# A change to a kernel

A Trainium2 kernel in raw Bass. Each change is traced through the code before it is run; then its result is given, and at the end why.

## The inputs

From the reference program:

~~~python
D_MODEL = 2048
BATCH = 1
SEQ = 512
DEPTH = 1
Q_BLOCK = 128
HEAD_WIDTH = 128
MLA_HEADS = (D_MODEL // 2) // HEAD_WIDTH
MLA_NOPE_DIM = 128
MLA_ROPE_DIM = 64
MLA_V_DIM = 128
MLA_QK_DIM = MLA_NOPE_DIM + MLA_ROPE_DIM
MLA_Q_RANK = 768
MLA_KV_RANK = 512
MLA_WIDTH = MLA_HEADS * MLA_V_DIM
FOX_HEADS = (D_MODEL // 2) // HEAD_WIDTH
FOX_HEAD_DIM = HEAD_WIDTH
FOX_WIDTH = FOX_HEADS * FOX_HEAD_DIM
D_MIX = MLA_WIDTH + FOX_WIDTH
ROPE_THETA = 10000.0
NORM_EPS = 1e-6
IN_SPLITS = (MLA_Q_RANK, MLA_KV_RANK, MLA_ROPE_DIM, MLA_WIDTH,
             FOX_WIDTH, FOX_WIDTH, FOX_WIDTH, FOX_HEADS, FOX_WIDTH)
D_IN = (MLA_Q_RANK + MLA_KV_RANK + MLA_ROPE_DIM + MLA_WIDTH
        + 4 * FOX_WIDTH + FOX_HEADS)
D_MIX_2 = D_MODEL
RMS_EPS = 1e-6
NEG_INF = -1e30
TINY = 1e-30
WIDTH_A = D_MIX_2 // 2
HEAD_DIM_A = 128
N_HEADS_A = WIDTH_A // HEAD_DIM_A
N_KV_A = 2
GROUP_A = N_HEADS_A // N_KV_A
KV_A = N_KV_A * HEAD_DIM_A
CMP_BLOCK = 32
CMP_STRIDE = 16
CMP_HIDDEN = 256
def setup_inputs(seed=0):
    out = dict(first_inputs(seed))
    for name, value in second_inputs(seed + 1).items():
        if name != "x":
            out[name + "_2"] = value
    return out
def setup_inputs(seed=0):
    import zlib
    import numpy as np
    out = dict(_drawn_inputs(seed))
    spreads = {}
    factors = {'g_q_latent': 8.0,
     'g_kv_latent': 7.053,
     'g_post': 4.019,
     'cmp_k_w1_2': 3.95,
     'cmp_k_w2_2': 3.97,
     'cmp_k_pos_2': 8.0,
     'cmp_v_pos_2': 6.965,
     'sinks_2': 27.795,
     'norm_g_2': 8.0,
     'final_g_2': 32.801}
    for name, (base, spread) in spreads.items():
        noise = np.random.default_rng([zlib.crc32(name.encode()), seed]).standard_normal(out[name].shape)
        drawn = base * np.exp(spread * noise) if base else spread * noise
        out[name] = __import__('jax').numpy.asarray(drawn.astype(out[name].dtype))
    for name, factor in factors.items():
        out[name] = (out[name] * factor).astype(out[name].dtype)
    return out
~~~

## The kernel

This version passes the check below. Parts that the changes do not touch are left out, as marked.

~~~python
import math
from contextlib import ExitStack
import concourse.bass as bass
from concourse import mybir
import numpy as np
F32 = mybir.dt.float32
F32R = mybir.dt.float32r
BF16 = mybir.dt.bfloat16
I32 = mybir.dt.int32
ALU = mybir.AluOpType
ACT = mybir.ActivationFunctionType
AX = mybir.AxisListType
S = 512
P = 128
NQ = S // P
D = 2048
KT = D // P
QR_T, KV_T = 6, 4
NHEAD = 8
NPAIR = 8
NCMP, JB = 31, 32
EPS = 1e-6
NEG = -1e30
SLOTS = 4
LEAD = 2
U_MISC = 0
U_FOX = 2
U_GATE = U_FOX + 8 * NHEAD
U_LAT = U_GATE + 16
U_MLA = U_LAT + 20
U_OUT1 = U_MLA + 32
U_CMPIN = U_OUT1 + 32
U_KV = U_CMPIN + 8
U_GA = U_KV + 16
# ... lines 35 to 37 left out
U_A = U_W2 + 3
U_KVB = U_A + 4 * (NHEAD - 1)
U_B = U_KVB + 4
U_OUT2 = U_B + 4 * NPAIR
U_END = U_OUT2 + 32
N_MISC = 0
N_FOX = 1
N_GATE = N_FOX + 4 * NHEAD
N_LAT = N_GATE + 8
N_MLA = N_LAT + 10
N_OUT1 = N_MLA + 28
N_CMPIN = N_OUT1 + 16
N_KV = N_CMPIN + 4
N_GA = N_KV + 8
N_A = N_GA + 1
N_KVB = N_A + 16
N_B = N_KVB + 2
N_OUT2 = N_B + 16
A_FOX, A_MLA, A_A = 0, 8, 16
ROW = [0, 128, 384, 768]
COL = [0, 512, 896, 1152]
CAUSAL = 1280
WROW = [0, 128, 384, 640]
WCOL = [0, 256, 512, 768]
BANDED = 896
EARLY = [0, 1, 2, 3, 4, 5, 8, 9, 6, 12, 13, 14, 15, 10, 11, 7]
NATURAL = list(range(KT))
X_PARTS = [0, 2, 4, 8, 12, KT]
POOL_TILES = 6
MLA_TILES = [6, 4, 4, 3, 3, 6, 4, 4]
FIRST_BANK = {2: 0, 3: 1, 4: 2}
SC_FOX, SC_MLA, SC_A, SC_B = 128 ** -0.5, 192 ** -0.5, 128 ** -0.5, 64 ** -0.5
class At:
    def __init__(self, base, lap=0, per=0):
        self.base, self.lap, self.per = base, lap, per
    def __call__(self, more=0):
        return self.base + more + self.lap * self.per if self.per else self.base + more
    def on(self, more):
        return At(self.base + more, self.lap, self.per)
    def slot(self):
        assert self.per % SLOTS == 0
        return self.base % SLOTS
    def round(self):
        r = self.base // SLOTS
        return r + self.lap * (self.per // SLOTS) if self.per else r
def build(nc, t):
    ctx = ExitStack()
    with ctx:
        _build(nc, t, ctx)
def _build(nc, d, ctx):
# ... lines 88 to 90 left out
    def place(name, shape, dtype=F32, offset=None):
        size = int(np.prod(shape[1:])) * (2 if dtype == BF16 else 4)
        if offset is None:
            offset = at["next"]
            at["next"] = offset + -(-size // 32) * 32
        at[name] = offset
        assert offset + size <= base + arena, (name, offset + size - base - arena)
        return nc.alloc_sbuf_tensor_at(name, shape, dtype, offset=offset)
# ... lines 99 to 104 left out
    rb = place("rb", [P, S])
    y = place("y", [P, S])
    yv = place("yv", [P, S])
    e_t = place("e_t", [P, S])
    gate = place("gate", [P, S])
# ... lines 110 to 112 left out
    ident = place("ident", [P, P])
    ones = place("ones", [P, P])
# ... lines 115 to 119 left out
    nm = place("nm", [P, 16])
    nms = place("nms", [P, 16])
    lsum = place("lsum", [P, 16])
    rinv = place("rinv", [P, 16])
    nsink = place("nsink", [P, 16])
    stage = at["next"]
    acc = place("acc", [P, S], offset=at["prob"])
# ... lines 127 to 129 left out
    def pair(name, shape, offset=None):
        size = 4 * int(np.prod(shape[1:]))
        if offset is None:
            offset = at["next"]
            at["next"] = offset + 2 * size
        return (place(name + "_h", shape, F32R, offset), place(name + "_l", shape, F32R, offset + size))
# ... lines 136 to 172 left out
    def group_kv(g, where):
        return {n: pair(f"{n}{g}", [P, S] if n[0] == "k" else [P, NQ, P], where + 4096 * i)
                for i, n in enumerate(("ks", "kw", "vs", "vw"))}
# ... lines 176 to 191 left out
    xr2 = [place("xr20", [P, S], offset=kv0), place("xr21", [P, S], offset=kv0 + 2048)]
# ... lines 193 to 198 left out
    def c(name, j=0, w=1):
        return cvec[:, cv[name][0] + j:cv[name][0] + j + w]
    def bank(name):
        return ctx.enter_context(nc.psum_tensor(name, [P, S], F32))
    sb = [bank(f"scores{i}") for i in range(4)]
    pj = [bank(f"strip{i}") for i in range(2)]
    po, px = bank("outputs"), bank("odds")
    def sem(name):
        return ctx.enter_context(nc.semaphore(name))
    raw_full = [sem(f"raw_full{s}") for s in range(SLOTS)]
    w_hi, w_lo, w_used = sem("w_hi"), sem("w_lo"), sem("w_used")
# ... lines 210 to 212 left out
    acc_ready, sum_done, ms_done, rs_done, rb_done = (sem("acc_ready"), sem("sum_done"), sem("ms_done"),
                                                      sem("rs_done"), sem("rb_done"))
    y_done, ev_act, r_done = sem("y_done"), sem("ev_act"), sem("r_done")
# ... lines 216 to 220 left out
                                                          sem("ptc_done"), sem("ptc_hi"), sem("ptc_lo"))
    red, tab, lfs, lft, cumd, selc = sem("red"), sem("tab"), sem("lfs"), sem("lft"), sem("cumd"), sem("selc")
    krd, lat_act, cumh = sem("krd"), sem("lat_act"), sem("cumh")
    xn_in, xn_done, xn_out, x_back = sem("xn_in"), sem("xn_done"), sem("xn_out"), sem("x_back")
    xn_in2 = sem("xn_in2")
    gad, hact, hdve, hpe, fin, stored = sem("gad"), sem("hact"), sem("hdve"), sem("hpe"), sem("fin"), sem("stored")
    blk_made, blk_hi, blk_lo, hid_turned = sem("blk_made"), sem("blk_hi"), sem("blk_lo"), sem("hid_turned")
    prescaled, fin_pool = sem("prescaled"), sem("fin_pool")
    scaled = sem("scaled")
    block = ctx.enter_context(nc.Block())
    @block.sync
    def _(sp):
        sp.dma_start(cvec[:, :n], d["cvec"]).then_inc(cvec_in, 16)
        def x_part(i):
            tiles = slice(X_PARTS[i], X_PARTS[i + 1])
            sp.dma_start(o[:, tiles, :], d["xt"][:, tiles, :]).then_inc(x_in[i], 16)
        def first_unit(u):
            sp.dma_start(raw[u][:, :], d["w"][u, :, :]).then_inc(raw_full[u], 16)
        first_unit(0)
        x_part(0)
        first_unit(1)
        x_part(1)
        x_part(2)
        first_unit(2)
        x_part(3)
        first_unit(3)
        x_part(4)
        for dst, name in ((ident, "ident"), (ones, "ones"), (identb, "identb"), (maskd, "maskd"), (maskw, "maskw"),
                          (maskc, "maskc")):
            sp.dma_start(dst[:, :], d[name]).then_inc(consts_in, 16)
        with sp.Fori(1, U_END // SLOTS) as r:
            for s in range(SLOTS):
                sp.wait_ge(w_lo, r * SLOTS + (s + 1 - SLOTS))
                sp.dma_start(raw[s][:, :], d["w"][bass.ds(r * SLOTS + s, 1), :, :].rearrange("a p n -> p (a n)"))\
                  .then_inc(raw_full[s], 16)
        for u in range(U_END // SLOTS * SLOTS, U_END):
            sp.wait_ge(w_lo, u + 1 - SLOTS)
            sp.dma_start(raw[u % SLOTS][:, :], d["w"][u, :, :]).then_inc(raw_full[u % SLOTS], 16)
        by_dve = by_pool = 0
        for i in range(KT):
            if i % 8 in (1, 4, 7):
                by_pool += 1
                sp.wait_ge(fin_pool, by_pool)
                j = by_pool - 1
            else:
                by_dve += 1
                sp.wait_ge(fin, by_dve)
                j = POOL_TILES + by_dve - 1
            sp.dma_start(d["out"][:, j, :], o[:, j, :]).then_inc(stored, 16)
        sp.wait_ge(stored, 16 * KT)
    @block.gpsimd
    def _(g):
        g.dma_start(posi[:, :], d["pos"]).then_inc(pos_in, 16)
        g.memset(acc[:, :], 0.0)
        for j in range(KT):
            g.drain()
            g.wait_ge(sq_done, j + 1)
            g.tensor_tensor(acc[:, :], acc[:, :], sq[j % 2][:, :], ALU.add).then_inc(sq_used, 1)
        g.drain()
        g.nop().then_inc(acc_ready, 1)
        g.wait_ge(x_lo, KT)
        g.dma_start(sel[:, :, :], d["sel"]).then_inc(tri_in, 16)
        g.dma_start(trif[:, :], d["tri"]).then_inc(tri_in, 16)
        g.wait_ge(o_done, 16)
        for j, w in ((0, 4), (4, 4), (8, 4), (12, 2)):
            g.dma_start(x_again[0][:, j:j + w, :], d["xt"][:, j:j + w, :]).then_inc(x_back, 16)
        g.dma_start(x_again[1][:, :, :], d["xt"][:, 14:16, :]).then_inc(x_back, 16)
        g.wait_ge(x_back, 16 * 5)
        for j in range(KT):
            g.wait_ge(scaled, j + 1)
            g.tensor_tensor(o[:, j, :], o[:, j, :], again[j][0][:, again[j][1], :], ALU.add).then_inc(xn_done, 1)
            if j % 4 == 3:
                g.wait_ge(xn_done, j + 1)
                g.dma_start(d["xn"][:, j - 3:j + 1, :], o[:, j - 3:j + 1, :]).then_inc(xn_out, 16)
        g.dma_start(cos2[:, :], d["cos_a"]).then_inc(tab2_in, 16)
        g.dma_start(sin2[:, :], d["sin_a"]).then_inc(tab2_in, 16)
        g.wait_ge(r_done, N_KVB)
        g.dma_start(cos2[:, :], d["cos_b"]).then_inc(tab2_in, 16)
        g.dma_start(sin2[:, :], d["sin_b"]).then_inc(tab2_in, 16)
        g.wait_ge(o_done, 32)
        for j in range(2):
            g.dma_start(xr2[j][:, :], d["xn"][:, j, :]).then_inc(xn_in if j == 0 else xn_in2, 16)
        with g.Fori(0, KT // 2 - 1) as i:
            for j in range(2):
                g.wait_ge(y_done, N_OUT2 + 1 + j + i * 2)
                g.dma_start(xr2[j][:, :], d["xn"][:, bass.ds(2 * i + 2 + j, 1), :].rearrange("p a n -> p (a n)"))\
                 .then_inc(xn_in if j == 0 else xn_in2, 16)
        g.wait_ge(prescaled, POOL_TILES)
        g.wait_ge(rb_done, 6)
        for j in range(POOL_TILES):
            g.tensor_tensor(o[:, j, :], o[:, j, :], rb[:, :], ALU.mult).then_inc(fin_pool, 1)
    def three(pe, out, ah, al, bh, bl, first, last, shared=False):
        pe.matmul(out, ah, bh, start=first, stop=False, skip_group_check=shared)
        pe.matmul(out, ah, bl, start=False, stop=False, skip_group_check=shared)
        return pe.matmul(out, al, bh, start=False, stop=last, skip_group_check=shared)
    def unit(pe, u, tiles, out, first, last, operand=(xh, xl), ready=None, free=None):
        s = u.slot()
        pe.wait_ge(w_lo, u(1))
        if free is not None:
            pe.wait_ge(y_done, free)
        for i, (a, b) in enumerate(tiles):
            if ready is not None:
                pe.wait_ge(ready[0], ready[1] + b + 1)
            cols = slice(128 * a, 128 * a + 128)
            ins = three(pe, out, wh[s][:, cols], wl[s][:, cols], operand[0][:, b, :], operand[1][:, b, :],
                        first and i == 0, last and i == len(tiles) - 1)
        ins.then_inc(w_used, 1)
    def half(pe, u, n_at, h, free, ready=None, into=None):
        unit(pe, u, [(i, 8 * h + i) for i in range(8)], (into or pj[n_at % 2])[:, :], h == 0, h == 1,
             ready=ready, free=free if h == 0 else None)
    def scores(pe, a, terms, last_a=None):
        for t in range(NQ):
            keys = slice(0, P * (t + 1))
            mine = slice(P * t, P * t + P)
            out = sb[t][:, keys]
            for qq, kk in terms:
                three(pe, out, qq[0][:, mine], qq[1][:, mine], kk[0][:, keys], kk[1][:, keys], True, False)
            yield t, out, mine, keys
    def causal(pe, t, a):
        pe.matmul(sb[t][:, P * t:P * t + P], identb[:, :], maskd[:, :], start=False, stop=True).then_inc(s_done, 1)
    def pe_scores(pe, a, terms, forget=False, stacked=None, masks=NQ):
        for t, out, mine, keys in scores(pe, a, terms):
            if stacked is not None:
                pe.matmul(out, stacked[:, mine], kr[0][:, keys], start=False, stop=False)
                pe.matmul(out, stacked[:, mine], kr[1][:, keys], start=False, stop=False)
            if forget:
                pe.matmul(out, selr[:, :], cum[:, keys], start=False, stop=False)
            if t % masks == masks - 1:
                for done in range(t + 1 - masks, t + 1):
                    causal(pe, done, a)
    def pe_turn(pe, a):
        pe.wait_ge(p_norm, a + 1)
        for t in range(NQ):
            for w in range(t, NQ):
                ins = pe.transpose(sb[t][:, P * (w - t):P * (w - t) + P], prob[:, ROW[w] + P * t:ROW[w] + P * t + P],
                                   ident[:, :])
            ins.then_inc(pt_done, 1)
    def pe_out(pe, a, vv, first=True, last=True, outs_done=None):
        if first and outs_done is not None:
            pe.wait_ge(o_done, outs_done)
        for t in range(NQ):
            pe.wait_ge(pt_lo, 4 * a + t + 1)
            cols = slice(COL[t], COL[t] + S - P * t)
            ins = three(pe, po[:, P * t:S], vv[0][:, t, :], vv[1][:, t, :], pth[:, cols], ptl[:, cols],
                        first and t == 0, last and t == NQ - 1)
        if last:
            ins.then_inc(pv_done, 1)
    def pe_turn_v(pe, strip, into=px):
        pe.wait_ge(y_done, strip)
        pe.wait_ge(r_done, strip - 1)
        for t in range(NQ):
            ins = pe.transpose(into[:, P * t:P * t + P], yv[:, P * t:P * t + P], ident[:, :])
        ins.then_inc(vt_done, 1)
    def pe_together(pe, u, n_at, steps, count, order=NATURAL, strips=(0, 1), squares=None):
        for j in steps:
            pe.wait_ge(x_lo, count + j + 1)
            for s in strips:
                at_ = At(u + 2 * (j // 8) + s)
                if j % 8 == 0:
                    pe.wait_ge(w_lo, at_(1))
                if j == 0 and n_at + s >= 2:
                    pe.wait_ge(y_done, n_at + s - 1)
                cols = slice(P * (j % 8), P * (j % 8) + P)
                ins = three(pe, pj[(n_at + s) % 2][:, :], wh[at_.slot()][:, cols], wl[at_.slot()][:, cols],
                            xh[:, order[j], :], xl[:, order[j], :], j == 0, j == KT - 1)
                if j % 8 == 7:
                    ins.then_inc(w_used, 1)
            if squares is not None:
                pe.wait_ge(sq_done, squares + j + 1)
                pe.matmul(px[:, :], ones[:, :], sq[j % 2][:, :], start=j == 0, stop=j == KT - 1).then_inc(sq_used, 1)
    def pe_sum(pe, i):
        pe.wait_ge(acc_ready, i + 1)
        pe.matmul(px[:, :], ones[:, :], acc[:, :], start=True, stop=True).then_inc(sum_done, 1)
    @block.tensor
    def _(pe):
        pe_together(pe, U_MISC, N_MISC, range(KT), 0)
        pe.wait_ge(consts_in, 16 * 6)
        pe_sum(pe, 0)
        half(pe, At(U_FOX + 2), N_FOX + 1, 0, None, into=sb[0])
        half(pe, At(U_FOX + 3), N_FOX + 1, 1, None, into=sb[0])
        half(pe, At(U_FOX + 4), N_FOX + 2, 0, None, into=sb[1])
        pe.wait_ge(lfs, 1)
        for t in range(NQ):
# ... lines 404 to 414 left out
        half(pe, At(U_FOX + 7), N_FOX + 3, 1, None)
        def fox(h, u, n_, last):
            for s in range(8):
                if s == 0:
                    pe.wait_ge(r_done, n_(-1))
                    pe.wait_ge(selc, h + 1)
                    pe_scores(pe, h, [(q, k)], forget=True)
# ... lines 422 to 454 left out
        def pe_mla_scores(a, qq, kk, part):
            pe_scores(pe, a, [(qq, kk)], stacked=qr[part])
        def mla(p, u, n_, steps):
# ... lines 458 to 471 left out
            pe_out(pe, a, va, outs_done=a)
            pe.wait_ge(r_done, n_(-1))
            pe_mla_scores(a + 1, qb, kb, 1)
            if not steps:
# ... lines 476 to 484 left out
            else:
                pe_together(pe, U_OUT1, N_OUT1, range(8, 13), 2 * KT - 6, EARLY)
                pe.wait_ge(r_done, n_(0))
            pe_out(pe, a + 1, vb, outs_done=a + 1)
        n0 = At(N_MLA)
        for s in range(8):
            if s == 1:
                pe.wait_ge(ms_done, 2)
                pe_sum(pe, 2)
            if s == 5:
                pe_turn_v(pe, n0(3))
            mla_unit(s, At(U_MLA), n0, True)
        with pe.Fori(0, 3) as p:
            mla(p, At(U_MLA + 8, p, 8), At(N_MLA + 7, p, 7), True)
        mla(3, At(U_OUT1), At(N_OUT1), False)
        pe_together(pe, U_OUT1, N_OUT1, range(13, KT), 2 * KT - 6, EARLY)
        with pe.Fori(0, KT // 2 - 1) as i:
            for s in range(4):
                half(pe, At(U_OUT1 + 4 + s, i, 4), N_OUT1 + s // 2, s % 2, N_OUT1 + 1 + s // 2 + i * 2)
        pe_sum(pe, 3)
        pe_together(pe, U_CMPIN, N_CMPIN, range(KT), 3 * KT - 6, squares=KT)
        for s in range(4, 8):
            half(pe, At(U_CMPIN + s), N_CMPIN + s // 2, s % 2, None, into=sb[s // 2 - 2])
        with pe.Fori(0, 2) as i:
            for s in range(4):
                half(pe, At(U_KV + s, i, 4), N_KV + s // 2, s % 2, N_KV - 1 + s // 2 + i * 2)
        for s in range(8):
            half(pe, At(U_KV + 8 + s), N_KV + 4 + s // 2, s % 2, N_KV + 3 + s // 2)
            if s in (2, 4, 6):
# ... lines 514 to 518 left out
        def turn_hidden(which):
            pe.wait_ge(gad, which + 1)
            for m in range(2):
                ins = pe.transpose(sb[2 + which][:, 64 * m:64 * m + 64], hid[:, P * m:P * m + P], ident[0:64, 0:64])
            ins.then_inc(hid_turned, 1)
        for which in range(2):
            pe.wait_ge(blk_lo, 2 * which + 2)
            for i in range(8):
                u = At(U_W1 + 8 * which + i)
                pe.wait_ge(w_lo, u(1))
                for a in range(4):
                    j = 4 * i + a
                    cols = slice(256 * a, 256 * a + 256)
                    ins = three(pe, sb[which][0:64, 0:256], blkp[which][0][:, j, :], blkp[which][1][:, j, :],
                                wh[u.slot()][:, cols], wl[u.slot()][:, cols], j == 0, j == JB - 1)
                ins.then_inc(w_used, 1)
                if which and i == 1:
                    turn_hidden(0)
# ... lines 537 to 541 left out
        pe.wait_ge(w_lo, u(1))
        pe.wait_ge(r_done, N_A)
        for which in range(2):
            for m in range(2):
# ... lines 546 to 614 left out
        def b_pair(p, u, n_, steps):
            a = 2 * NHEAD + 16
            pe.wait_ge(r_done, n_(-1))
            b_scores(p)
            if steps:
# ... lines 620 to 644 left out
                                pth[:, cols], ptl[:, cols], hh == 0 and t == 0, hh == 1 and t == NQ - 1, True)
            ins.then_inc(pv_done, 1)
        with pe.Fori(0, NPAIR - 1) as p:
            b_pair(p, At(U_B + 4, p, 4), At(N_B + 2, p, 2), True)
        b_pair(NPAIR - 1, At(U_OUT2), At(N_OUT2), False)
        pe_together(pe, U_OUT2, N_OUT2, range(15, KT), 4 * KT - 6)
        with pe.Fori(0, KT // 2 - 1) as i:
            for s in range(4):
                half(pe, At(U_OUT2 + 4 + s, i, 4), N_OUT2 + s // 2, s % 2, N_OUT2 + 1 + s // 2 + i * 2)
        pe_sum(pe, 4)
    def act_hi(a, u, cols=1024):
        s = u.slot()
        a.wait_ge(raw_full[s], (u.round() + 1) * 16)
        if u.per or u.base >= SLOTS:
            a.wait_ge(w_used, u(1 - SLOTS))
        a.activation(wh[s][:, :cols], raw[s][:, :cols], ACT.Copy).then_inc(w_hi, 1)
    def act_part(a, n_, dst, src):
        a.wait_ge(y_done, n_ + 1)
        a.activation(dst, src, ACT.Copy).then_inc(ev_act, 1)
    def act_part_v(a, turned, dst, src=px):
        a.wait_ge(vt_done, turned)
        a.activation(dst, src[:, :].rearrange("p (t d) -> p t d", t=NQ), ACT.Copy).then_inc(ev_act, 1)
    def act_gate(a, n_, src):
        a.wait_ge(y_done, n_ + 1)
        a.activation(e_t[:, :], src, ACT.Tanh, scale=0.5).then_inc(ev_act, 1)
    def act_exps(a, i, scale):
        a.wait_ge(nm_done, i + 1)
        for t in range(NQ):
            w = P * (t + 1)
            a.activation(prob[:, ROW[t]:ROW[t] + w], sb[t][:, 0:w], ACT.Exp, bias=nms[:, t:t + 1], scale=scale,
                         accum_out=lsum[:, t:t + 1]).then_inc(p_exp, 1)
    def act_turned(a, i):
        for t in range(NQ):
            a.wait_ge(pt_done, 4 * i + t + 1)
            w = S - P * t
            a.activation(pth[:, COL[t]:COL[t] + w], sb[t][:, 0:w], ACT.Copy).then_inc(pt_hi, 1)
    def act_rms(a, i):
        a.wait_ge(ms_done, i + 1)
        a.activation(nrt[:, :], nrm[:, :], ACT.Ln)
        a.drain()
        a.activation(nrt[:, :], nrt[:, :], ACT.Exp, scale=-0.5).then_inc(rs_done, 1)
    @block.scalar
    def _(a):
        a.wait_ge(cvec_in, 16)
        a.activation(nms[:, 0:1], c("invf"), ACT.Copy)
        act_hi(a, At(0))
        act_hi(a, At(1))
        for j in range(KT):
            if j in X_PARTS:
                a.wait_ge(x_in[X_PARTS.index(j)], 16)
            a.activation(xh[:, j, :], o[:, j, :], ACT.Copy, scale=c("g_pre", j)).then_inc(x_hi, 1)
            if j >= 2:
                a.wait_ge(sq_used, j - 1)
# ... lines 698 to 704 left out
        act_rms(a, 0)
        a.wait_ge(y_done, 1)
        a.activation(kr[0][0:64, :], y[0:64, :], ACT.Copy)
        a.activation(kr[0][64:128, :], y[0:64, :], ACT.Copy).then_inc(ev_act, 1)
        act_hi(a, At(7))
        act_part(a, N_FOX, q[0][:, :], y[:, :])
# ... lines 711 to 718 left out
        a.wait_ge(cumd, 1)
        a.activation(cum[0:64, :], px[0:64, :], ACT.Copy, scale=1.0 / SC_FOX).then_inc(cumh, 1)
        act_hi(a, At(9))
        a.wait_ge(krd, 1)
        def act_sel(i, reg):
            a.activation(selr[:, :], sel[:, reg, :].rearrange("p a n -> p (a n)") if not isinstance(reg, int)
                         else sel[:, reg, :], ACT.Copy).then_inc(selc, 1)
        act_sel(0, 0)
        act_hi(a, At(10))
# ... lines 728 to 758 left out
        def two_strips(u, evac):
            act_hi(a, u.on(2))
            act_hi(a, u.on(3))
            evac(0)
            act_hi(a, u.on(4))
            act_hi(a, u.on(5))
            evac(1)
        with a.Fori(0, 2) as i:
            two_strips(At(U_GATE + 8, i, 4), lambda j: act_gate(a, N_GATE + 4 + j + i * 2, y[:, :]))
        def lat_square(n_, src):
            a.wait_ge(y_done, n_ + 1)
            a.activation(e_t[:, :], src, ACT.Square).then_inc(ev_act, 1)
        def lat_hi(tiles):
            for j in tiles:
                g_ = c("g_q", j) if j < QR_T else c("g_kv", j - QR_T)
                a.activation(xh[:, j, :], lat[:, j, :], ACT.Copy, scale=g_).then_inc(x_hi, 1)
# ... lines 775 to 788 left out
        def mla_evacs(n_, k_):
            if k_ in (2, 6):
                return
            if k_ == 3:
                a.wait_ge(y_done, n_(3) + 1)
                a.activation(qr[0][0:64, :], y[0:64, :], ACT.Copy)
                a.activation(qr[1][64:128, :], y[64:128, :], ACT.Copy).then_inc(ev_act, 1)
                return
            dst = {0: qa, 1: ka, 4: qb, 5: kb}[k_]
            act_part(a, n_(k_), dst[0][:, :], (yv if k_ == 4 else y)[:, :])
        def mla_hi(u, s):
            m = (s + LEAD) % 8
            act_hi(a, u.on(s + LEAD), 1024 if m < 2 else 128 * MLA_TILES[m])
# ... lines 802 to 815 left out
        def out_hi(tiles):
            for j in tiles:
                a.activation(xh[:, j, :], o[:, j, :], ACT.Copy).then_inc(x_hi, 1)
# ... lines 819 to 857 left out
        mla(3, At(U_OUT1), At(N_OUT1), False)
        out_hi(EARLY[13:15])
        a.wait_ge(o_done, 16)
        out_hi(EARLY[15:])
        def out_square(n_, src):
            a.wait_ge(y_done, n_ + 1)
            a.activation(e_t[:, :], src, ACT.Square).then_inc(ev_act, 1)
        for j in range(2):
            act_hi(a, At(U_OUT1 + 4 + j))
        for j in range(2):
            out_square(N_OUT1 + j, o[:, j, :])
        with a.Fori(0, KT // 2 - 1) as i:
            two_strips(At(U_OUT1 + 4, i, 4), lambda j: out_square(
                N_OUT1 + 2 + j + i * 2, o[:, bass.ds(2 * i + 2 + j, 1), :].rearrange("p a n -> p (a n)")))
        act_hi(a, At(U_CMPIN + 2))
        act_hi(a, At(U_CMPIN + 3))
        act_rms(a, 3)
        for j in range(KT):
            a.wait_ge(xn_done, j + 1)
            a.activation(xh[:, j, :], o[:, j, :], ACT.Copy, scale=c("g_2", j)).then_inc(x_hi, 1)
            if j >= 2:
                a.wait_ge(sq_used, KT + j - 1)
            a.activation(sq[j % 2][:, :], o[:, j, :], ACT.Square).then_inc(sq_done, 1)
            if j in (11, 13):
                act_hi(a, At(U_CMPIN + (j - 3) // 2))
        act_hi(a, At(U_CMPIN + 6))
# ... lines 884 to 887 left out
        def kv_loop(base, nbase, first_turn):
            for g_ in range(2):
                def evac(j):
                    n_ = nbase + 2 * g_ + j
                    if first_turn is None:
                        blocks_hi(2 * g_ + j)
                        act_part(a, n_, kvg[g_][("ks", "kw")[j]][0][:, :], y[:, :])
                    else:
                        act_part_v(a, first_turn + 2 * g_ + j, kvg[g_][("vs", "vw")[j]][0][:, :, :])
                two_strips(At(base + 4 * g_), evac)
        def blocks_hi(i):
            a.wait_ge(blk_made, i + 1)
            a.activation(blkp[i // 2][0][:, 16 * (i % 2):16 * (i % 2) + 16, :], blk[:, :, :], ACT.Copy).then_inc(blk_hi, 1)
        kv_loop(U_KV, N_KV, None)
        kv_loop(U_KV + 8, N_KV + 4, 17)
# ... lines 903 to 905 left out
        a.activation(gat[:, :, :], px[:, :].rearrange("p (t d) -> p t d", t=NQ)[:, :, 0:24], ACT.Tanh,
                     scale=0.5).then_inc(ev_act, 1)
        def hidden_hi(which):
            a.wait_ge(hid_turned, which + 1)
            a.activation(hidp[0][:, which, :, :], sb[2 + which][:, 0:P].rearrange("p (m c) -> p m c", m=2), ACT.Copy,
                         scale=0.5).then_inc(hact, 1)
# ... lines 912 to 1008 left out
        for j in range(2):
            out_square(N_OUT2 + j, o[:, j, :])
        with a.Fori(0, KT // 2 - 2) as i:
            two_strips(At(U_OUT2 + 4, i, 4), lambda j: out_square(
                N_OUT2 + 2 + j + i * 2, o[:, bass.ds(2 * i + 2 + j, 1), :].rearrange("p a n -> p (a n)")))
        for j in range(POOL_TILES):
            a.activation(o[:, j, :], o[:, j, :], ACT.Copy, scale=c("g_fin", j)).then_inc(prescaled, 1)
        act_hi(a, At(U_END - 2))
        act_hi(a, At(U_END - 1))
        for j in range(2):
            out_square(N_OUT2 + 14 + j, o[:, 14 + j, :])
        act_rms(a, 5)
    def lo(v_, u, cols=1024):
        s = u.slot()
        v_.wait_ge(w_hi, u(1))
        v_.tensor_tensor(wl[s][:, :cols], raw[s][:, :cols], wh[s][:, :cols].bitcast(F32), ALU.subtract)\
          .then_inc(w_lo, 1)
    def take(v_, n_, bank_, used, times, dst):
        v_.drain()
        v_.wait_ge(w_used, used)
        src = pj[bank_] if isinstance(bank_, int) else bank_
        v_.tensor_tensor(dst, src[:, :], times[:, :], ALU.mult).then_inc(y_done, 1)
    def take_rope(v_, bank_, used, cos_, sin_, half_, dst, rows=P, bump=True):
        v_.drain()
        v_.wait_ge(w_used, used)
        src = pj[bank_] if isinstance(bank_, int) else bank_
        for p0 in range(0, rows, 2 * half_):
            a_, b_ = slice(p0, p0 + half_), slice(p0 + half_, p0 + 2 * half_)
            v_.tensor_tensor(e_t[a_, :], src[b_, :], sin_[a_, :], ALU.mult)
            v_.tensor_tensor(e_t[b_, :], src[a_, :], sin_[b_, :], ALU.mult)
        v_.tensor_tensor(dst, src[0:rows, :], cos_[0:rows, :], ALU.mult)
        v_.drain()
        v_.tensor_tensor(dst, dst, e_t[0:rows, :], ALU.add).then_inc(y_done, 1)
    def rest(v_, n_, dst, src, hi):
        v_.drain()
        v_.wait_ge(ev_act, n_ + 1)
        v_.tensor_tensor(dst, src, hi.bitcast(F32), ALU.subtract).then_inc(r_done, 1)
    def rest_y(v_, n_, pr):
        rest(v_, n_, pr[1][:, :], y[:, :], pr[0][:, :])
    def rest_v(v_, n_, pr, src=px):
        rest(v_, n_, pr[1][:, :, :], src[:, :].rearrange("p (t d) -> p t d", t=NQ), pr[0][:, :, :])
    def silu(v_, n_, dst):
        v_.drain()
        v_.wait_ge(ev_act, n_ + 1)
        v_.scalar_tensor_tensor(dst, e_t[:, :], 1.0, y[:, :], ALU.add, ALU.mult).then_inc(r_done, 1)
    def maxima(v_, i, scale):
        v_.drain()
        for t in range(NQ):
            v_.wait_ge(s_done, 4 * i + t + 1)
            v_.tensor_reduce(nm[:, t:t + 1], sb[t][:, 0:P * (t + 1)], AX.X, ALU.max, negate=True)
        v_.drain()
        v_.tensor_scalar(nms[:, 0:4], nm[:, 0:4], scale, None, ALU.mult).then_inc(nm_done, 1)
    def divide(v_, i, times=None):
        v_.drain()
        v_.wait_ge(p_exp, 4 * i + 4)
        v_.reciprocal(rinv[:, 0:4], lsum[:, 0:4])
        v_.drain()
        if times is not None:
            v_.tensor_tensor(rinv[:, 0:4], rinv[:, 0:4], times, ALU.mult)
            v_.drain()
        for t in range(NQ):
            cols = slice(ROW[t], ROW[t] + P * (t + 1))
            ins = v_.tensor_scalar(prob[:, cols], prob[:, cols], rinv[:, t:t + 1], None, ALU.mult)
        ins.then_inc(p_norm, 1)
    def turned(v_, i):
        for t in range(NQ):
            v_.wait_ge(pt_hi, 4 * i + t + 1)
            w = S - P * t
            cols = slice(COL[t], COL[t] + w)
            v_.tensor_tensor(ptl[:, cols], sb[t][:, 0:w], pth[:, cols].bitcast(F32), ALU.subtract)\
              .then_inc(pt_lo, 1)
    def head_out(v_, i, dst, by):
        v_.drain()
        v_.wait_ge(pv_done, i + 1)
        v_.scalar_tensor_tensor(dst, po[:, :], 0.5, by, ALU.mult, ALU.mult).then_inc(o_done, 1)
    def o_at(reg):
        if isinstance(reg, int):
            return o[:, reg, :]
        return o[:, bass.ds(reg, 1), :].rearrange("p a n -> p (a n)")
    def rms_ms(v_, i, width):
        v_.drain()
        if i == 4:
            v_.wait_ge(sq_used, 2 * KT)
        else:
            v_.wait_ge(sum_done, i + 1 if i < 4 else 5)
        v_.tensor_scalar(nrm[:, :], px[:, :], 1.0 / width, EPS, ALU.mult, ALU.add).then_inc(ms_done, 1)
    def rms_rb(v_, i, dst):
        v_.drain()
        v_.wait_ge(rs_done, i + 1)
        v_.tensor_tensor(e_t[:, :], nrt[:, :], nrt[:, :], ALU.mult)
        v_.drain()
        v_.scalar_tensor_tensor(e_t[:, :], e_t[:, :], -0.5, nrm[:, :], ALU.mult, ALU.mult)
        v_.drain()
        v_.scalar_tensor_tensor(dst[:, :], e_t[:, :], 1.5, nrt[:, :], ALU.add, ALU.mult).then_inc(rb_done, 1)
        v_.drain()
    @block.vector
    def _(v_):
        v_.wait_ge(cvec_in, 16)
        v_.wait_ge(pos_in, 16)
        def angles():
            v_.tensor_copy(ang[0][:, :], posi[:, :])
            v_.drain()
            v_.tensor_scalar(ang[0][:, :], ang[0][:, :], c("invf"), None, ALU.mult)
            v_.drain()
            v_.tensor_scalar(ang[1][:, :], ang[0][:, :], 1.0 / (2 * math.pi), 12582912.0, ALU.mult, ALU.add)
            v_.drain()
            v_.tensor_scalar(ang[1][:, :], ang[1][:, :], -12582912.0, None, ALU.add)
        def reduce_angles():
            c1 = 6.28125
            c2 = float(np.float32(np.round((2 * math.pi - c1) * 2 ** 20) / 2 ** 20))
            c3 = 2 * math.pi - c1 - c2
            for part in (c1, c2, c3):
                v_.drain()
                v_.scalar_tensor_tensor(ang[0][:, :], ang[1][:, :], -part, ang[0][:, :], ALU.mult, ALU.add)
        def both_angles():
            pi = 3.1415925
            v_.drain()
            v_.tensor_scalar(ang[2][:, :], ang[0][:, :], math.pi / 2, None, ALU.add)
            v_.drain()
            v_.tensor_scalar(ang[1][:, :], ang[2][:, :], math.pi, -2 * math.pi, ALU.is_gt, ALU.mult)
            v_.tensor_scalar(ang[0][:, :], ang[0][:, :], pi, -pi, ALU.min, ALU.max)
            v_.drain()
            v_.tensor_tensor(ang[2][:, :], ang[2][:, :], ang[1][:, :], ALU.add)
            v_.drain()
            v_.tensor_scalar(ang[2][:, :], ang[2][:, :], pi, -pi, ALU.min, ALU.max).then_inc(tab, 1)
# ... lines 1134 to 1136 left out
        def x_rest(j, src, g_, count):
            v_.wait_ge(x_hi, count + j + 1)
            if g_ is None:
                v_.tensor_tensor(xl[:, j, :], src, xh[:, j, :].bitcast(F32), ALU.subtract).then_inc(x_lo, 1)
            else:
                v_.scalar_tensor_tensor(xl[:, j, :], src, g_, xh[:, j, :].bitcast(F32), ALU.mult, ALU.subtract)\
                  .then_inc(x_lo, 1)
# ... lines 1144 to 1234 left out
        def two_strips(u, evac):
            lo(v_, u.on(2))
            lo(v_, u.on(3))
            evac(0, u(2))
            lo(v_, u.on(4))
            lo(v_, u.on(5))
            evac(1, u(4))
        with v_.Fori(0, 2) as i:
            def evac(j, used):
                take(v_, None, (N_GATE + j) % 2, used, rb, y[:, :])
                silu(v_, N_GATE + 4 + j + i * 2, o_at(4 + j + i * 2))
# ... lines 1246 to 1248 left out
        def lat_evac(n_, into):
            v_.drain()
            v_.wait_ge(ev_act, n_ + 1)
            v_.tensor_tensor(into[:, :], into[:, :], e_t[:, :], ALU.add).then_inc(r_done, 1)
        for first, laps, into in ((0, 3, acc), (3, 1, sq[0])):
            with v_.Fori(first, first + laps) as i:
                def evac(j, used):
                    take(v_, None, (N_LAT + j) % 2, used, rb,
                         lat[:, bass.ds(i * 2 + j, 1), :].rearrange("p a n -> p (a n)"))
                    lat_evac(N_LAT + j + i * 2, into)
                two_strips(At(U_LAT, i, 4), evac)
        v_.drain().then_inc(acc_ready, 1)
        def lat_lo(tiles):
            for j in tiles:
                x_rest(j, lat[:, j, :], c("g_q", j) if j < QR_T else c("g_kv", j - QR_T), KT)
# ... lines 1264 to 1276 left out
        def mla_lo(u, s):
            m = (s + LEAD) % 8
            lo(v_, u.on(s + LEAD), 1024 if m < 2 else 128 * MLA_TILES[m])
        def mla_take(k_, used, first=False):
            from_ = sb[FIRST_BANK[k_]] if first and k_ in FIRST_BANK else k_ % 2
            if k_ == 3:
                take_rope(v_, from_, used, cosq, sinq, 32, y[:, :])
            else:
                take(v_, None, from_, used, rq if k_ in (0, 4) else rkv,
                     yv[:, :] if k_ in (2, 4, 6) else y[:, :])
        dst = {0: qa, 1: ka, 4: qb, 5: kb}
        def rest_of(n_, k_):
            if k_ == 3:
                v_.drain()
                v_.wait_ge(ev_act, n_(3) + 1)
                v_.tensor_tensor(qr[0][64:128, :], y[0:64, :], qr[0][0:64, :].bitcast(F32), ALU.subtract)
                v_.tensor_tensor(qr[1][0:64, :], y[64:128, :], qr[1][64:128, :].bitcast(F32), ALU.subtract)\
                  .then_inc(r_done, 1)
                return
            rest(v_, n_(k_), dst[k_][1][:, :], (yv if k_ == 4 else y)[:, :], dst[k_][0][:, :])
# ... lines 1297 to 1314 left out
        def out_lo(steps_):
            for j in steps_:
                v_.wait_ge(x_hi, 2 * KT - 6 + j + 1)
                v_.tensor_tensor(xl[:, EARLY[j], :], o[:, EARLY[j], :], xh[:, EARLY[j], :].bitcast(F32), ALU.subtract)\
                  .then_inc(x_lo, 1)
# ... lines 1320 to 1367 left out
        with v_.Fori(0, 3) as p:
            mla(p, At(U_MLA + 8, p, 8), At(N_MLA + 7, p, 7), True)
        mla(3, At(U_OUT1), At(N_OUT1), False)
        out_lo(range(13, KT))
        v_.memset(acc[:, :], 0.0)
        def add_square(n_):
            v_.drain()
            v_.wait_ge(ev_act, n_)
            v_.tensor_tensor(acc[:, :], acc[:, :], e_t[:, :], ALU.add).then_inc(r_done, 1)
        def out1(first, i):
            def evac(j, used):
                v_.drain()
                v_.wait_ge(w_used, used)
                v_.tensor_copy(o_at(first + j + i * 2), pj[(N_OUT1 + j) % 2][:, :]).then_inc(y_done, 1)
                add_square(N_OUT1 + 1 + first + j + i * 2)
            return evac
        for j in range(2):
            lo(v_, At(U_OUT1 + 4 + j))
        for j in range(2):
            out1(0, 0)(j, U_OUT1 + 3 + j)
        with v_.Fori(0, KT // 2 - 1) as i:
            two_strips(At(U_OUT1 + 4, i, 4), out1(2, i))
        v_.drain().then_inc(acc_ready, 1)
        lo(v_, At(U_CMPIN + 2))
        rms_ms(v_, 3, D)
        lo(v_, At(U_CMPIN + 3))
        rms_rb(v_, 3, rb)
        def scale_tile(j):
            v_.scalar_tensor_tensor(o[:, j, :], o[:, j, :], c("g_post", j), rb[:, :], ALU.mult, ALU.mult)\
              .then_inc(scaled, 1)
        for j in range(3):
            scale_tile(j)
        for j in range(KT):
            if j + 3 < KT:
                scale_tile(j + 3)
            x_rest(j, o[:, j, :], c("g_2", j), 3 * KT - 6)
            if j in (12, 14):
                lo(v_, At(U_CMPIN + j // 2 - 2))
# ... lines 1406 to 1412 left out
        def take_cmp(j, used):
            b = (N_CMPIN + j) % 2 if j < 2 else sb[j - 2]
            if j < 2:
                take_rope(v_, b, used, cos2, sin2, 64, cmp_in[0][:, j, :])
            else:
                take(v_, None, b, used, rb, cmp_in[1][:, j - 2, :])
            v_.drain().then_inc(r_done, 1)
        take_cmp(0, U_CMPIN + 3)
        take_cmp(1, U_CMPIN + 4)
# ... lines 1422 to 1427 left out
        def blocks(i):
            pos = c("pos_v" if i // 2 else "pos_k", 0, 32)
            jh = i % 2
            v_.drain()
            for g_ in range(2):
                src = cmp_in[i // 2][:, g_, :].rearrange("p (c j) -> p c j", j=16)
                ins = v_.tensor_tensor(blk[:, :, 32 * g_:32 * g_ + NCMP],
                                       src[:, jh:jh + NCMP, :].rearrange("p c j -> p j c"),
                                       pos[:, 16 * jh:16 * jh + 16].unsqueeze(2).to_broadcast([P, 16, NCMP]), ALU.add)
            ins.then_inc(blk_made, 1)
        def blocks_lo(i):
            v_.drain()
            v_.wait_ge(blk_hi, i + 1)
            half_ = slice(16 * (i % 2), 16 * (i % 2) + 16)
            v_.tensor_tensor(blkp[i // 2][1][:, half_, :], blk[:, :, :], blkp[i // 2][0][:, half_, :].bitcast(F32),
                             ALU.subtract).then_inc(blk_lo, 1)
        for g_ in range(2):
            def evac(j, used):
                blocks(2 * g_ + j)
                take_rope(v_, (N_KV + j) % 2, used, cos2, sin2, 64, y[:, :])
                blocks_lo(2 * g_ + j)
                rest_y(v_, N_KV + 2 * g_ + j - 4, kvg[g_][("ks", "kw")[j]])
            two_strips(At(U_KV + 4 * g_), evac)
        for g_ in range(2):
            def evac(j, used):
                take(v_, None, (N_KV + j) % 2, used, rb, yv[:, :])
                rest_v(v_, N_KV + 4 + 2 * g_ + j - 4, kvg[g_][("vs", "vw")[j]])
# ... lines 1455 to 1460 left out
        def hidden_lo(which):
            v_.drain()
            v_.wait_ge(hact, 2 * which + 2)
            v_.scalar_tensor_tensor(hidp[1][:, which, :, :], sb[2 + which][:, 0:P].rearrange("p (m c) -> p m c", m=2),
                                    0.5, hidp[0][:, which, :, :].bitcast(F32), ALU.mult, ALU.subtract).then_inc(hdve, 1)
# ... lines 1466 to 1492 left out
            def gate_of(branch):
                return gat[:, :, bass.ds(h * 3 + branch, 1)].rearrange("p t a -> p (t a)")
# ... lines 1495 to 1615 left out
        v_.memset(acc[:, :], 0.0)
        def out2(first, i):
            def evac(j, used):
                v_.drain()
                v_.wait_ge(xn_in if j == 0 else xn_in2, 16 * (first // 2 + 1) + i * 16)
                v_.wait_ge(w_used, used)
                v_.tensor_tensor(o_at(first + j + i * 2), pj[(N_OUT2 + j) % 2][:, :], xr2[j][:, :], ALU.add)\
                  .then_inc(y_done, 1)
                add_square(N_OUT2 + 1 - 4 + first + j + i * 2)
            return evac
        for j in range(2):
            lo(v_, At(U_OUT2 + 4 + j))
        for j in range(2):
            out2(0, 0)(j, U_OUT2 + 3 + j)
        with v_.Fori(0, KT // 2 - 2) as i:
            two_strips(At(U_OUT2 + 4, i, 4), out2(2, i))
        lo(v_, At(U_END - 2))
        lo(v_, At(U_END - 1))
        out2(14, 0)(0, U_END - 2)
        out2(14, 0)(1, U_END)
        v_.drain().then_inc(acc_ready, 1)
        rms_ms(v_, 5, D)
        rms_rb(v_, 5, rb)
        for j in range(POOL_TILES, KT):
            v_.scalar_tensor_tensor(o[:, j, :], o[:, j, :], c("g_fin", j), rb[:, :], ALU.mult, ALU.mult)\
              .then_inc(fin, 1)
def kernel(**inputs):
    import concourse.bacc as bacc
    from concourse.bass_utils import run_bass_kernel_spmd
    a = {k_: np.asarray(v_) for k_, v_ in inputs.items()}
    f = np.float32
    def cols(g):
        return np.ascontiguousarray(g.reshape(-1, P).T)
    units = []
    def put(tiles):
        u = np.zeros((P, 1024), f)
        for i, tile in enumerate(tiles):
            u[:, P * i:P * i + tile.shape[1]] = tile
        units.append(u)
    def strip(w, order, per=8):
        kt = w.shape[0] // P
        for k0 in range(0, kt, per):
            put([w[P * i:P * i + P][:, order] for i in range(k0, min(k0 + per, kt))])
# ... lines 1659 to 1709 left out
    both = [np.concatenate([64 * p + r(64), 64 * (p + 8) + r(64)]) for p in range(NPAIR)]
# ... lines 1711 to 1727 left out
    bf = np.broadcast_to(np.tile(a["b_forget"][0], NQ), (P, 4 * NHEAD))
# ... lines 1729 to 1754 left out
    d = {k_: nc.dram_tensor(f"in_{k_}", v_.shape, mybir.dt.from_np(v_.dtype), kind="ExternalInput").ap()
         for k_, v_ in arrays.items()}
    d["xn"] = nc.dram_tensor("xn", (P, KT, S), F32, kind="Internal").ap()
    d["out"] = nc.dram_tensor("out", (P, KT, S), F32, kind="ExternalOutput").ap()
# ... lines 1759 to 1763 left out
~~~

## The check

Each version is built for the chip and then run in the instruction-level simulator with its race detector on. The run must end, and the outputs must be finite and agree with the reference within bounds. A version can fail by a data race, a semaphore race, a deadlock, NaN or inf, wrong values, a read of memory that it has not written, or a refusal by the build. The simulator fills memory that was never written with NaN and refuses most reads of bytes that still belong to an earlier tile.

## Change 1, to the kernel above

~~~diff
--- before.py
+++ after.py
@@ -63,7 +63,8 @@
 EARLY = [0, 1, 2, 3, 4, 5, 8, 9, 6, 12, 13, 14, 15, 10, 11, 7]
 NATURAL = list(range(KT))
 X_PARTS = [0, 2, 4, 8, 12, KT]
-POOL_TILES = 6
+POOL_TILES = 5
+POOL_AT = (2, 5, 8, 11, 14)
 MLA_TILES = [6, 4, 4, 3, 3, 6, 4, 4]
 FIRST_BANK = {2: 0, 3: 1, 4: 2}
 SC_FOX, SC_MLA, SC_A, SC_B = 128 ** -0.5, 192 ** -0.5, 128 ** -0.5, 64 ** -0.5
@@ -227,6 +228,7 @@
     blk_made, blk_hi, blk_lo, hid_turned = sem("blk_made"), sem("blk_hi"), sem("blk_lo"), sem("hid_turned")
     prescaled, fin_pool = sem("prescaled"), sem("fin_pool")
     scaled = sem("scaled")
+    diag_done, spread = sem("diag_done"), sem("spread")
     block = ctx.enter_context(nc.Block())
     @block.sync
     def _(sp):
@@ -258,7 +260,7 @@
             sp.dma_start(raw[u % SLOTS][:, :], d["w"][u, :, :]).then_inc(raw_full[u % SLOTS], 16)
         by_dve = by_pool = 0
         for i in range(KT):
-            if i % 8 in (1, 4, 7):
+            if i in POOL_AT:
                 by_pool += 1
                 sp.wait_ge(fin_pool, by_pool)
                 j = by_pool - 1
@@ -391,6 +393,22 @@
     def pe_sum(pe, i):
         pe.wait_ge(acc_ready, i + 1)
         pe.matmul(px[:, :], ones[:, :], acc[:, :], start=True, stop=True).then_inc(sum_done, 1)
+    def pe_token_sums(pe, i, squared):
+        pe.wait_ge(acc_ready, i + 1)
+        for t in range(NQ):
+            pe.matmul(px[:, t:t + 1], acc[:, P * t:P * t + P], ones[:, 0:1], start=t == 0, stop=False,
+                      skip_group_check=True)
+        pe.wait_ge(ev_act, squared)
+        for t in range(NQ):
+            ins = pe.matmul(px[:, t:t + 1], e_t[:, P * t:P * t + P], ones[:, 0:1], start=False, stop=t == NQ - 1,
+                            skip_group_check=True)
+        ins.then_inc(sum_done, 1)
+    def pe_spread(pe, k_):
+        for t in range(NQ):
+            pe.wait_ge(diag_done, NQ * k_ + t + 1)
+            ins = pe.matmul(po[:, P * t:P * t + P], ones[:, :], gate[:, P * t:P * t + P], start=t == 0, stop=t == NQ - 1,
+                            skip_group_check=True)
+        ins.then_inc(spread, 1)
     @block.tensor
     def _(pe):
         pe_together(pe, U_MISC, N_MISC, range(KT), 0)
@@ -501,7 +519,8 @@
         with pe.Fori(0, KT // 2 - 1) as i:
             for s in range(4):
                 half(pe, At(U_OUT1 + 4 + s, i, 4), N_OUT1 + s // 2, s % 2, N_OUT1 + 1 + s // 2 + i * 2)
-        pe_sum(pe, 3)
+        pe_token_sums(pe, 3, N_OUT1 + KT)
+        pe_spread(pe, 0)
         pe_together(pe, U_CMPIN, N_CMPIN, range(KT), 3 * KT - 6, squares=KT)
         for s in range(4, 8):
             half(pe, At(U_CMPIN + s), N_CMPIN + s // 2, s % 2, None, into=sb[s // 2 - 2])
@@ -651,7 +670,8 @@
         with pe.Fori(0, KT // 2 - 1) as i:
             for s in range(4):
                 half(pe, At(U_OUT2 + 4 + s, i, 4), N_OUT2 + s // 2, s % 2, N_OUT2 + 1 + s // 2 + i * 2)
-        pe_sum(pe, 4)
+        pe_token_sums(pe, 4, N_OUT2 + KT - 4)
+        pe_spread(pe, 1)
     def act_hi(a, u, cols=1024):
         s = u.slot()
         a.wait_ge(raw_full[s], (u.round() + 1) * 16)
@@ -683,6 +703,9 @@
         a.activation(nrt[:, :], nrm[:, :], ACT.Ln)
         a.drain()
         a.activation(nrt[:, :], nrt[:, :], ACT.Exp, scale=-0.5).then_inc(rs_done, 1)
+    def act_root(a, i):
+        a.wait_ge(ms_done, i + 1)
+        a.activation(nms[:, 0:4], nm[:, 0:4], ACT.Sqrt).then_inc(rs_done, 1)
     @block.scalar
     def _(a):
         a.wait_ge(cvec_in, 16)
@@ -864,6 +887,7 @@
             a.activation(e_t[:, :], src, ACT.Square).then_inc(ev_act, 1)
         for j in range(2):
             act_hi(a, At(U_OUT1 + 4 + j))
+        a.activation(nms[:, 8:9], c("invf"), ACT.Sqrt)
         for j in range(2):
             out_square(N_OUT1 + j, o[:, j, :])
         with a.Fori(0, KT // 2 - 1) as i:
@@ -871,7 +895,7 @@
                 N_OUT1 + 2 + j + i * 2, o[:, bass.ds(2 * i + 2 + j, 1), :].rearrange("p a n -> p (a n)")))
         act_hi(a, At(U_CMPIN + 2))
         act_hi(a, At(U_CMPIN + 3))
-        act_rms(a, 3)
+        act_root(a, 3)
         for j in range(KT):
             a.wait_ge(xn_done, j + 1)
             a.activation(xh[:, j, :], o[:, j, :], ACT.Copy, scale=c("g_2", j)).then_inc(x_hi, 1)
@@ -1015,9 +1039,12 @@
             a.activation(o[:, j, :], o[:, j, :], ACT.Copy, scale=c("g_fin", j)).then_inc(prescaled, 1)
         act_hi(a, At(U_END - 2))
         act_hi(a, At(U_END - 1))
+        a.activation(nms[:, 8:9], c("invf"), ACT.Sqrt)
         for j in range(2):
             out_square(N_OUT2 + 14 + j, o[:, 14 + j, :])
-        act_rms(a, 5)
+        act_root(a, 5)
+        a.wait_ge(spread, 2)
+        a.activation(rb[:, :], po[:, :], ACT.Copy).then_inc(rb_done, 1)
     def lo(v_, u, cols=1024):
         s = u.slot()
         v_.wait_ge(w_hi, u(1))
@@ -1101,6 +1128,21 @@
         v_.drain()
         v_.scalar_tensor_tensor(dst[:, :], e_t[:, :], 1.5, nrt[:, :], ALU.add, ALU.mult).then_inc(rb_done, 1)
         v_.drain()
+    def token_rms(v_, i):
+        v_.wait_ge(sum_done, i + 1 if i < 4 else 5)
+        v_.tensor_scalar(nm[:, 0:4], px[:, 0:4], 1.0 / D, EPS, ALU.mult, ALU.add).then_inc(ms_done, 1)
+        v_.wait_ge(rs_done, i + 1)
+        v_.reciprocal(rinv[:, 0:4], nms[:, 0:4])
+        v_.drain()
+        v_.tensor_tensor(rinv[:, 4:8], rinv[:, 0:4], rinv[:, 0:4], ALU.mult)
+        v_.drain()
+        v_.scalar_tensor_tensor(rinv[:, 4:8], rinv[:, 4:8], -0.5, nm[:, 0:4], ALU.mult, ALU.mult)
+        v_.drain()
+        v_.scalar_tensor_tensor(rinv[:, 4:8], rinv[:, 4:8], 1.5, rinv[:, 0:4], ALU.add, ALU.mult)
+        v_.drain()
+        for t in range(NQ):
+            v_.tensor_scalar(gate[:, P * t:P * t + P], ident[:, :], rinv[:, 4 + t:5 + t], None, ALU.mult)\
+              .then_inc(diag_done, 1)
     @block.vector
     def _(v_):
         v_.wait_ge(cvec_in, 16)
@@ -1374,26 +1416,31 @@
             v_.drain()
             v_.wait_ge(ev_act, n_)
             v_.tensor_tensor(acc[:, :], acc[:, :], e_t[:, :], ALU.add).then_inc(r_done, 1)
-        def out1(first, i):
+        def out1(first, i, last=False):
             def evac(j, used):
                 v_.drain()
                 v_.wait_ge(w_used, used)
                 v_.tensor_copy(o_at(first + j + i * 2), pj[(N_OUT1 + j) % 2][:, :]).then_inc(y_done, 1)
-                add_square(N_OUT1 + 1 + first + j + i * 2)
+                if last and j == 1:
+                    v_.drain().then_inc(r_done, 1)
+                else:
+                    add_square(N_OUT1 + 1 + first + j + i * 2)
+                if last and j == 0:
+                    v_.drain().then_inc(acc_ready, 1)
             return evac
         for j in range(2):
             lo(v_, At(U_OUT1 + 4 + j))
         for j in range(2):
             out1(0, 0)(j, U_OUT1 + 3 + j)
-        with v_.Fori(0, KT // 2 - 1) as i:
+        with v_.Fori(0, KT // 2 - 2) as i:
             two_strips(At(U_OUT1 + 4, i, 4), out1(2, i))
-        v_.drain().then_inc(acc_ready, 1)
+        two_strips(At(U_CMPIN - 4), out1(14, 0, True))
+        token_rms(v_, 3)
         lo(v_, At(U_CMPIN + 2))
-        rms_ms(v_, 3, D)
         lo(v_, At(U_CMPIN + 3))
-        rms_rb(v_, 3, rb)
+        v_.wait_ge(spread, 1)
         def scale_tile(j):
-            v_.scalar_tensor_tensor(o[:, j, :], o[:, j, :], c("g_post", j), rb[:, :], ALU.mult, ALU.mult)\
+            v_.scalar_tensor_tensor(o[:, j, :], o[:, j, :], c("g_post", j), po[:, :], ALU.mult, ALU.mult)\
               .then_inc(scaled, 1)
         for j in range(3):
             scale_tile(j)
@@ -1632,12 +1679,14 @@
         lo(v_, At(U_END - 2))
         lo(v_, At(U_END - 1))
         out2(14, 0)(0, U_END - 2)
-        out2(14, 0)(1, U_END)
         v_.drain().then_inc(acc_ready, 1)
-        rms_ms(v_, 5, D)
-        rms_rb(v_, 5, rb)
+        v_.wait_ge(xn_in2, 16 * 8)
+        v_.wait_ge(w_used, U_END)
+        v_.tensor_tensor(o[:, 15, :], pj[(N_OUT2 + 1) % 2][:, :], xr2[1][:, :], ALU.add).then_inc(y_done, 1)
+        token_rms(v_, 5)
+        v_.wait_ge(spread, 2)
         for j in range(POOL_TILES, KT):
-            v_.scalar_tensor_tensor(o[:, j, :], o[:, j, :], c("g_fin", j), rb[:, :], ALU.mult, ALU.mult)\
+            v_.scalar_tensor_tensor(o[:, j, :], o[:, j, :], c("g_fin", j), po[:, :], ALU.mult, ALU.mult)\
               .then_inc(fin, 1)
 def kernel(**inputs):
     import concourse.bacc as bacc
~~~

### Trace

**Step 1. The hunks, in order.**
- `POOL_TILES` goes from 6 to 5, and `POOL_AT = (2, 5, 8, 11, 14)` is new.
- Semaphores `diag_done` and `spread` are new.
- The store loop on sync uses `i in POOL_AT`.
- `pe_token_sums` has PE read `acc`, `e_t` and `ones`, write `px[:, 0:4]`, wait on `acc_ready` and `ev_act`, and increment `sum_done`.
- `pe_spread` has PE read `ones` and `gate`, write `po`, wait on `diag_done`, and increment `spread`.
- Both replace `pe_sum(pe, 3)` and `pe_sum(pe, 4)`.
- `act_root` takes the Sqrt of `nm[:, 0:4]` into `nms[:, 0:4]` and increments `rs_done`. It replaces `act_rms` 3 and 5.
- Two Sqrt activations of `c("invf")` into `nms[:, 8:9]` are new.
- ACT copies `po` into `rb` at the end and increments `rb_done`.
- `token_rms` on DVE uses `px`, `nm`, `rinv` and `gate`. It replaces `rms_ms`/`rms_rb` for 3 and 5.
- `out1` gets a `last` form and its loop is one trip shorter; the `out2` tail is reordered.
- `scale_tile` and the final DVE loop read `po` instead of `rb`.

**Step 2. Store order.** `POOL_AT` has five members below 16, so `by_pool` reaches 5 and `by_dve` reaches 11. The Pool tiles are j = 0..4 and the DVE tiles are j = 5..15, the last being 5 + 11 - 1 = 15. DVE's loop `range(POOL_TILES, KT)` makes 11 `fin` increments, ACT makes five `prescaled` increments, and Pool makes five `fin_pool` increments if it reaches its loop. The counts agree.

**Step 3. Shorter `out1` loop.** Do the peeled trip's units match? The old last trip was i = 6, with base U_OUT1 + 4 + 24 = U_OUT1 + 28. `At(U_CMPIN - 4)` is U_OUT1 + 32 - 4, the same. `evac` gets `used` of U_OUT1 + 30 and U_OUT1 + 32, and tiles 14 and 15. ACT still runs seven trips, and its `act_hi` units line up. The 16th `r_done` is kept by `v_.drain().then_inc(r_done, 1)`. Nothing shifts.

**Step 4. Squares through `e_t`.** Could ACT's square 15 overwrite `e_t` while DVE still adds square 14? `out_square` waits for the `y_done` of strip 15. That increment follows `add_square` of 14 and a drain, both in `out1` and in the `out2` tail (`v_.drain().then_inc(acc_ready, 1)`). PE waits `ev_act` at N_OUT1 + 16, and the old last `add_square` waited N_OUT1 + 1 + 15. At the end N_OUT2 + 12 equals N_OUT2 + 1 - 4 + 15. The next writer of `e_t` on DVE comes after `sum_done`. This is ordered.

**Step 5. Token sums in PSUM.** `lhsT` is `acc[:, 128t:128t+128]` and the moving operand is `ones[:, 0:1]`, so the output is [128, 1], one sum per token. Only t = 0 has `start`. The Trainium skill's PSUM page says that it clears the bits of the whole bank, so columns 1..3 are first overwritten and then the `e_t` sums are added. That is the page's idiom with disjoint columns. `token_rms` reads after `sum_done` 4, and at the end 5 (`i + 1 if i < 4 else 5`). The values are right.

**Step 6. The rsqrt and the spread.** `nm` holds ms and `nms` its root. `rinv[:, 0:4]` is r, and the refinement (-0.5 r² ms + 1.5) r is a Newton step. Drains separate the dependent steps, and the `ms_done`/`rs_done` waits cover the ACT hop. `gate` block t is a diagonal, and ones.T @ diag gives each token's factor on every partition of `po`. PE waits `NQ * k_ + t + 1` on `diag_done`: 1..4, then 5..8. DVE waits `spread` before reading. `gate`'s earlier uses are partly in omitted lines (a_head and b_pair among them), which do not decide the point below.

**Step 7. The end of `out2`.** For tile 15 the old wait was 16 * (14 // 2 + 1) = 128; the new one is 16 * 8 = 128. `w_used` U_END is kept. The dropped last `r_done` has no printed waiter past it.

**Step 8. Removed increments.** `rms_rb` did two things: it wrote its destination and ran `.then_inc(rb_done, 1)`. Who still counts `rb_done`? Pool has the untouched line `g.wait_ge(rb_done, 6)`, which guards the read of `rb` in `g.tensor_tensor(o[:, j, :], o[:, j, :], rb[:, :], ALU.mult)`.

In the old code that wait had to stand for `rms_rb(v_, 5, rb)`, the sixth norm (indices 0..5). If more increments had existed, the wait would have been met before the final `rb`; if fewer, it would never have been met. So the old total was 6.

The diff removes `rms_rb(v_, 3, rb)` and `rms_rb(v_, 5, rb)`, which is minus two. It adds one increment, ACT's `a.activation(rb[:, :], po[:, :], ACT.Copy).then_inc(rb_done, 1)`. `token_rms` increments `ms_done` and `diag_done` but never `rb_done`. The new total is 5.

No hunk touches the Pool wait or supplies a sixth increment. Norms 0, 1, 2, 4 and the final copy leave the semaphore at 5.

**Step 9. Following it.** Pool stands at `g.wait_ge(rb_done, 6)` for ever, so `fin_pool` stays 0. Sync stores the DVE tiles for i = 0 and 1, then at i = 2 waits `fin_pool` 1 for ever. `stored` never reaches 256.

**Step 10. Remaining places.** At the end ACT copies `po` while DVE's final loop reads `po`, and both wait only for `spread` 2. The skill's PSUM page says that a ScalarE read with a VectorE read on one bank and quadrant is a collision on the chip. Both are reads, so no data depends on their order; whether the race detector counts it is not settled by the code.

The dummy Sqrt takes `c("invf")`, whose host values are in an omitted part. A negative entry would be no valid input to Sqrt.

**Step 11. Weighing.** The read/read overlap on `po` and the sign of `invf` are possible faults. The missing `rb_done` increment holds on every schedule: 5 increments against a wait for 6, with the output stores behind it. The forecast is a run that never ends.

Verdict before the run: it deadlocks (chance of passing: 4 in 100).

### Result

The version failed with a data race.

~~~text
PsumBankConflict: PSUM bank conflict (core 0): Activation READ(outputs) and the earlier DVE READ(outputs) both use PSUM bank 6, partitions 0-31, and nothing orders them: the earlier instruction is DVE instruction #1683 and engine Activation is only synchronized with DVE instructions through #1672.
Prior Instruction I-8401 : DVE TensorScalarPtr out=[dt.float32@o_63_set+7680:[[8192, 128], [1, 512]]] in=[dt.float32@o_63_set+7680:[[8192, 128], [1, 512]], dt.float32@cvec_78_set+73:[[256, 128], [1, 1]], dt.float32@outputs_set:[[512, 128], [1, 512]]] op0=AluOpType.mult reverse0=False op1=AluOpType.mult reverse1=False apply_transpose=False is_tensor_scalar_addr=False is_scalar_tensor_tensor=True is_tensor_tensor_scan=False negate_second_output=False  update:S[fin]++1
Current Instruction I-6219 : ACT Activation wait:S[spread]>=2 out=[dt.float32@rb_64_set:[[512, 128], [1, 512]]] in=[dt.float32@outputs_set:[[512, 128], [1, 512]], 0, 1, 0] func=ActivationFunctionType.Copy  update:S[rb_done]++1
~~~

## Trying a fix

Step 10 names this overlap: ACT's copy I-6219 and DVE's final loop, through #1683, both read `po`, bank 6; ACT is ordered only through #1672. DVE must wait for the copy's `rb_done`, its fifth increment. Step 8's slip stands too: Pool waits for 6 and needs 5.

~~~diff
--- before.py
+++ after.py
@@ -309,5 +309,5 @@
                  .then_inc(xn_in if j == 0 else xn_in2, 16)
         g.wait_ge(prescaled, POOL_TILES)
-        g.wait_ge(rb_done, 6)
+        g.wait_ge(rb_done, 5)
         for j in range(POOL_TILES):
             g.tensor_tensor(o[:, j, :], o[:, j, :], rb[:, :], ALU.mult).then_inc(fin_pool, 1)
@@ -1686,4 +1686,5 @@
         token_rms(v_, 5)
         v_.wait_ge(spread, 2)
+        v_.wait_ge(rb_done, 5)
         for j in range(POOL_TILES, KT):
             v_.scalar_tensor_tensor(o[:, j, :], o[:, j, :], c("g_fin", j), po[:, :], ALU.mult, ALU.mult)\
~~~

ACT's copy waits only for `spread` 2, so DVE can wait for its completion without a cycle, and both its tiles and Pool's then follow the fifth `rb_done`. The main risk is that count: some calls of `rms_rb` are left out, though the old wait of 6 fits four remaining calls plus the copy. Pool's multiplications and all the stores were never seen to finish, so a hidden fault there is possible but unlikely. Chance of passing: 88 in 100.

The patched version passed the check.

The pass bears out both halves: with DVE behind the fifth `rb_done`, the copy and the final loop still read the same bank but are now ordered, and Pool and the stores finish. The count of 5 rested on left-out calls. Neither hunk was tested alone, and the patched version was not run on a chip. It gives up the overlap of the copy with DVE's loop, and makes `v_.wait_ge(spread, 2)` redundant. Holding ACT until `fin` 11 would order the pair too, but would put Pool's multiplications behind DVE's whole loop.

## Why change 1 failed

Two engines on one PSUM bank and quadrant need an order, reads included: the message and the Trainium skill's PSUM page agree. Before the change `rb` in SBUF fed DVE's final loop, so no such pair read `po` there. On a chip, the page measured such reads raising `PSUM_COLLISION`, mostly with wrong data, when they overlap. For the second fault: a wait must not exceed its semaphore's total.

The trace in hindsight. Step 10 found the very pair and set it aside: "Both are reads, so no data depends on their order; whether the race detector counts it is not settled by the code". The page it cited says that colliding reads mostly get wrong data. Step 11 then called the overlap "possible", though two equal waits on `spread` 2 with nothing between leave the readers unordered on every schedule.

The conflict is also met first: ACT's copy supplies the last `rb_done` increment, so it arises before the missing increment can be felt as an end without progress.

Steps 8 and 9 are likely right about a second, later fault. The patched version lowers Pool's wait to `g.wait_ge(rb_done, 5)` and passes, which fits a total of 5. The hang itself was not run.

To carry over. When a change moves a shared operand from SBUF to PSUM, list every access to that bank and require an order, directly or through a chain of waits, between any two accesses by different engines to the same quadrant of it, reads included. Equal waits on one producer do not order the readers.
